# A change to a kernel

A Trainium2 kernel in raw Bass. Each change is traced through the code before it is run; then its result is given, and at the end why.

## The inputs

From the reference program:

~~~python
D_MODEL = 1024
BATCH = 1
SEQ = 2048
DEPTH = 1
DEC_BATCH = 8
DEC_SEQ = 16
PAST_LEN = 256
CHUNK = 64
LEFT_CHUNKS = 8
LEFT_CONTEXT = LEFT_CHUNKS * CHUNK
MIX_WIDTH = D_MODEL
HEAD_DIM = 64
ATT_WIDTH = MIX_WIDTH // 2
RWKV_WIDTH = MIX_WIDTH - ATT_WIDTH
ATT_HEADS = ATT_WIDTH // HEAD_DIM
RWKV_HEADS = RWKV_WIDTH // HEAD_DIM
MAX_REL_DIST = 128
DECAY_LORA = 64
ICLR_LORA = 64
RMS_EPS = 1e-6
GN_EPS = 64e-5
ATT_COLS = 4 * ATT_WIDTH
RWKV_SHIFT_COLS = 3 * RWKV_WIDTH + DECAY_LORA + ICLR_LORA
IN_COLS = ATT_COLS + RWKV_SHIFT_COLS + RWKV_WIDTH
kernel_name = 'hymba_chunkattn_rwkv7_stream_step'
F32 = jnp.float32
_drawn_inputs = setup_inputs
def setup_inputs(seed: int = 0) -> dict:
    key = jax.random.key(seed)
    ks = jax.random.split(key, 24)
    n = lambda i, shape: jax.random.normal(ks[i], shape, F32)
    win = min(LEFT_CONTEXT, PAST_LEN)
    return {
        'x_prompt': n(0, (BATCH, SEQ, D_MODEL)),
        'x_sample': n(1, (DEC_BATCH, DEC_SEQ, D_MODEL)),
        'cache_attn_k': n(2, (DEPTH, DEC_BATCH, ATT_HEADS, win, HEAD_DIM)),
        'cache_attn_v': n(3, (DEPTH, DEC_BATCH, ATT_HEADS, win, HEAD_DIM)),
        'state_rwkv_wkv': 0.1 * n(4, (DEPTH, DEC_BATCH, RWKV_HEADS, HEAD_DIM, HEAD_DIM)),
        'state_rwkv_shift': n(5, (DEPTH, DEC_BATCH, 1, RWKV_SHIFT_COLS)),
        'norm_gain': 1.0 + 0.05 * n(6, (DEPTH, D_MODEL)),
        'w_in': n(7, (DEPTH, D_MODEL, IN_COLS)) * D_MODEL ** -0.5,
        'q_norm_gain': 1.0 + 0.05 * n(8, (DEPTH, HEAD_DIM)),
        'k_norm_gain': 1.0 + 0.05 * n(9, (DEPTH, HEAD_DIM)),
        'rel_pos_bias': 0.1 * n(10, (DEPTH, ATT_HEADS, 2 * MAX_REL_DIST + 1)),
        'shift_mix': jax.random.uniform(ks[11], (DEPTH, RWKV_SHIFT_COLS), F32),
        'decay_base': jax.random.uniform(ks[12], (DEPTH, RWKV_WIDTH), F32, -6.0, -1.0),
        'decay_lora_up': 0.1 * n(13, (DEPTH, DECAY_LORA, RWKV_WIDTH)),
        'iclr_base': 0.1 * n(14, (DEPTH, RWKV_WIDTH)),
        'iclr_lora_up': n(15, (DEPTH, ICLR_LORA, RWKV_WIDTH)) * ICLR_LORA ** -0.5,
        'key_remove_scale': 0.85 + 0.05 * n(16, (DEPTH, RWKV_WIDTH)),
        'key_iclr_scale': 1.0 + 0.05 * n(17, (DEPTH, RWKV_WIDTH)),
        'bonus_scale': 0.1 * n(18, (DEPTH, RWKV_HEADS, HEAD_DIM)),
        'out_norm_gain': 1.0 + 0.05 * n(19, (DEPTH, RWKV_WIDTH)),
        'out_norm_bias': 0.01 * n(20, (DEPTH, RWKV_WIDTH)),
        'w_out': n(21, (DEPTH, MIX_WIDTH, D_MODEL)) * MIX_WIDTH ** -0.5,
    }
def setup_inputs(seed=0):
    import zlib
    import numpy as np
    out = dict(_drawn_inputs(seed))
    spreads = {}
    factors = {'q_norm_gain': 8.0, 'rel_pos_bias': 8.0, 'out_norm_gain': 3.085, 'out_norm_bias': 23.124}
    for name, (base, spread) in spreads.items():
        noise = np.random.default_rng([zlib.crc32(name.encode()), seed]).standard_normal(out[name].shape)
        drawn = base * np.exp(spread * noise) if base else spread * noise
        out[name] = __import__('jax').numpy.asarray(drawn.astype(out[name].dtype))
    for name, factor in factors.items():
        out[name] = (out[name] * factor).astype(out[name].dtype)
    return out
~~~

## The kernel

This version passes the check below. Parts that the changes do not touch are left out, as marked.

~~~python
import math
from contextlib import ExitStack
import concourse.bass as bass
from concourse import mybir
F32 = mybir.dt.float32
F32R = mybir.dt.float32r
ACT = mybir.ActivationFunctionType
ALU = mybir.AluOpType
AX_X = mybir.AxisListType.X
P = 128
D = 1024
KT = D // P
# ... lines 13 to 16 left out
TILES = 16
DEC = TILES
NS, SL = 8, 16
PAST = 256
SLOTS = 5
WIN = SLOTS * P
NEAR = 2 * P
FAR = WIN - NEAR
# ... lines 25 to 31 left out
def wait(eng, sem, value):
    if isinstance(value, int) and value <= 0:
        return
    eng.wait_ge(sem, value)
# ... lines 36 to 54 left out
class Shared:
    def __init__(self, nc, ctx):
        self.nc = nc
        self.base = (nc.sbuf_base + 31) // 32 * 32
        ctx.enter_context(nc.sbuf_tensor("slab", [P, SHARED_W], F32))
        def sem(name):
            return ctx.enter_context(nc.semaphore("n_" + name))
# ... lines 62 to 74 left out
        self.gate_w = [self.place("gate_w_" + n, [P, 2, KT, AW], AT_X + i * KT * D, F32R) for i, n in enumerate(("hi", "lo"))]
        self.gate_x = [self.place("gate_x_" + n, [P, KT, P], AT_GATE_X + i * D, F32R) for i, n in enumerate(("hi", "lo"))]
        self.out_w = [self.place("out_w_" + n, [P, KT, D], AT_X + i * KT * D, F32R) for i, n in enumerate(("hi", "lo"))]
# ... lines 78 to 82 left out
RING = SLOTS + 1
GAIN_AT, QK_GAIN_AT, FAR_AT, K_GAIN_AT, ATT_CONST_W = 0, KT, KT + 2, KT + 2 + H, KT + 2 + H + HD
def attention_phase(nc, io, shared):
    with ExitStack() as ctx:
        def sb(name, shape, dt=F32):
            return ctx.enter_context(nc.sbuf_tensor("a_" + name, shape, dt))
# ... lines 89 to 92 left out
        def bank(name, n=1):
            return ctx.enter_context(nc.psum_tensor("a_ps_" + name, [P, n * 512], F32))
        QKV = 3 * AW
        NP = 4
        OLD = WIN - P
        PAIR_W = 2 * WIN
# ... lines 99 to 103 left out
        x_hi, x_lo = ([sb(f"x_{n}0", [P, KT, P], F32R), at(f"x_{n}1", [P, KT, P], AT_XT + (2 + i) * D, F32R)]
                      for i, n in enumerate(("hi", "lo")))
        stage = at("stage", [P, 3 * QKV], AT_TEMP)
        w_raw = [stage[:, i * QKV:(i + 1) * QKV] for i in range(3)]
        probs = [stage[:, i * PAIR_W:(i + 1) * PAIR_W].rearrange("p (e w) -> p e w", e=2) for i in range(2)]
        pT = stage[:, 2 * PAIR_W:3 * PAIR_W].rearrange("p (e j n) -> p e j n", e=2, j=SLOTS)
        ident = sb("ident", [P, P])
        consts = sb("consts", [P, ATT_CONST_W])
        gainT, k_gain = consts[:, GAIN_AT:GAIN_AT + KT], consts[:, K_GAIN_AT:K_GAIN_AT + HD]
        old_bias, new_bias = sb("old_bias", [P, H, OLD]), sb("new_bias", [P, H, P])
        qk, qk_sq_out = (at(n, [P, 2, AW], AT_TEMP + 3 * QKV + i * 2 * AW) for i, n in enumerate(("qk", "qk_sq")))
        k_out = sb("k_out", [P, AW])
        qT = sb("qT", [P, NP, P])
        kT = sb("kT", [P, NP, RING, P])
        v = sb("v", [P, RING, AW])
        oT, o_tok = sb("oT", [P, NP, P]), sb("o", [P, H, HD])
        small = sb("small", [P, 80])
        sumsq, logms, rstd, eps = (small[:, i:i + 1] for i in range(4))
        neg_max = [small[:, 4 + 2 * i:6 + 2 * i] for i in range(2)]
        row_sum = [small[:, 8 + 8 * i:16 + 8 * i] for i in range(2)]
        row_inv = small[:, 24:32]
        qk_ss, qk_rstd = small[:, 32:48], small[:, 48:64]
# ... lines 126 to 131 stand in the diff
        w_hi_ready, w_lo_ready = sem("w_hi_ready"), sem("w_lo_ready")
        x_loaded = [sem(f"x_loaded{i}") for i in range(2)]
        x_sumsq, x_logms, x_rstd, x_scaled = sem("x_sumsq"), sem("x_logms"), sem("x_rstd"), sem("x_scaled")
        x_turned, xT_ready, xT_stored = sem("x_turned"), sem("xT_ready"), sem("xT_stored")
# ... lines 136 to 139 left out
        qk_turned, qkT_ready = sem("qk_turned"), sem("qkT_ready")
        new_scored, scored, biased, max_ready = sem("new_scored"), sem("scored"), sem("biased"), sem("max_ready")
        p_ready, p_turned, pT_ready, pv_done = sem("p_ready"), sem("p_turned"), sem("pT_ready"), sem("pv_done")
        oT_ready, o_turned = sem("oT_ready"), sem("o_turned")
        inv_ready, out_ready, out_stored = sem("inv_ready"), sem("out_ready"), sem("out_stored")
# ... lines 145 to 147 left out
        block = ctx.enter_context(nc.Block())
        def x_rows(n):
            return xs if n == DEC else xp[n * P:(n + 1) * P, :]
        def first_slot(t):
# ... lines 152 to 162 stand in the diff
                wait(sp, x_turned, 2 * (n - 1))
                sp.dma_start(x_tok[n % 2][:], x_rows(n)).then_inc(x_loaded[n % 2], 16)
            def load_w(k):
                wait(sp, w_lo_ready, k - 2)
                sp.dma_start(w_raw[k % 3], io["w_in"][0, k * P:(k + 1) * P, 0:QKV]).then_inc(w_loaded[k % 3], 16)
            def store_xT(n):
                sp.wait_ge(xT_ready, 2 * n + 2)
# ... lines 170 to 178 left out
            def store_o(t):
                sp.wait_ge(out_ready, t + 1)
                sp.dma_start(io["o_att"][t * P:(t + 1) * P, :], o_tok[:].rearrange("p h d -> p (h d)")).then_inc(out_stored, 16)
            def load_for_projection():
                sp.wait_ge(xT_stored, 16 * (TILES + 1))
                sp.dma_start(shared.raw[0][:].rearrange("p k n -> p (k n)"), io["w_shift"][0]).then_inc(shared.shift_w_loaded[0], 16)
                sp.wait_ge(x_turned, 2 * (DEC + 1))
                sp.wait_ge(proj_ready, 3 * TILES)
# ... lines 187 to 201 left out
            sp.dma_start(old_bias[:, :, FAR:OLD], io["near_bias"][:, :, 0:P]).then_inc(bias_loaded, 16)
# ... lines 203 to 206 left out
            for t in range(TILES):
# ... lines 208 to 218 left out
            sp.wait_ge(qkT_ready, 2 * (DEC + 1))
# ... lines 220 to 223 left out
            store_o(TILES - 1)
# ... lines 225 to 227 left out
            sp.wait_ge(xT_stored, 16 * (TILES + 1))
            sp.wait_ge(out_stored, 16 * TILES)
        @block.gpsimd
        def _(pool):
            nc.gpsimd.memset(ident[:], 0.0).then_inc(ident_zero, 1)
            pool.wait_ge(ident_zero, 1)
            nc.gpsimd.affine_select(out=ident[:], in_=ident[:], compare_op=ALU.not_equal, fill=1.0, base=0,
# ... lines 235 to 254 left out
            nc.gpsimd.tensor_tensor(old_bias[:, :, FAR:OLD], old_bias[:, :, FAR:OLD], far, ALU.subtract).then_inc(bias_less, 1)
# ... lines 256 to 260 left out
            for t in range(TILES):
# ... lines 262 to 271 left out
        def _(act):
            act.preload_act_table_set(ACT_TABLES)
            def norm_stats(n):
                act.wait_ge(x_loaded[n % 2], 16 * (n // 2 + 1))
                wait(act, xT_ready, 2 * n)
# ... lines 277 to 287 left out
            def split_hi(n):
                act.wait_ge(xT_ready, 2 * n + 2)
                wait(act, proj_ready, 3 * (n - 1))
                nc.scalar.activation(x_hi[n % 2][:], xT[:], ACT.Copy).then_inc(x_hi_ready, 1)
            def split_w(k):
                act.wait_ge(w_loaded[k % 3], 16 * (k // 3 + 1))
                nc.scalar.activation(w_hi[:, k, :], w_raw[k % 3], ACT.Copy).then_inc(w_hi_ready, 1)
            def product(n, g):
                return ps_s[:, g * 512:(g + 1) * 512] if n == 0 else ps_proj[:]
            def read_qk(n, g):
                act.wait_ge(proj_ready, 3 * n + g + 1)
                wait(act, qk_turned, 2 * (n - 1) + g + 1)
                if n > 12 and g == 1:
                    act.wait_ge(k_kept, n - 12)
                nc.scalar.activation(qk[:, g, :], product(n, g), ACT.Copy).then_inc(proj_read, 1)
            def read_v(n):
                act.wait_ge(proj_ready, 3 * n + 3)
                wait(act, pv_done, NP * (n - 1))
                nc.scalar.activation(v[:, n % RING, :], product(n, 2), ACT.Copy).then_inc(proj_read, 1)
            def square_qk(n, g):
                act.wait_ge(proj_read, 3 * n + g + 1)
                wait(act, qk_summed, n)
                nc.scalar.activation(qk_sq_out[:, g, :], qk[:, g, :], ACT.Square).then_inc(qk_sq, 1)
# ... lines 311 to 316 left out
            def read_qT(n):
                act.wait_ge(qk_turned, 2 * n + 1)
                wait(act, scored, NP * n)
                nc.scalar.activation(qT[:], ps_turn[:].rearrange("p (c n) -> p c n", c=NP), ACT.Copy,
                                     scale=consts[:, QK_GAIN_AT:QK_GAIN_AT + 1]).then_inc(qkT_ready, 1)
            def read_kT(n):
                act.wait_ge(qk_turned, 2 * n + 2)
                wait(act, scored, NP * (n - 1))
                nc.scalar.activation(kT[:, :, n % RING, :], ps_turn[:].rearrange("p (c n) -> p c n", c=NP), ACT.Copy,
                                     scale=consts[:, QK_GAIN_AT + 1:QK_GAIN_AT + 2]).then_inc(qkT_ready, 1)
            def exps(t, c):
                s, lo = NP * t + c, first_slot(t)
                act.wait_ge(max_ready, s + 1)
                if c == 0:
                    wait(act, inv_ready, t - 1)
                for e in range(2):
                    nc.scalar.activation(probs[s % 2][:, e, lo * P:WIN], probs[s % 2][:, e, lo * P:WIN], ACT.Exp,
# ... lines 334 to 351 stand in the diff
                nc.scalar.activation(oT[:], ps_out[:].rearrange("p (c n) -> p c n", c=NP), ACT.Copy).then_inc(oT_ready, 1)
            act.wait_ge(consts_loaded, 16)
            norm_stats(0)
            split_hi(0)
# ... lines 356 to 358 left out
            for k in range(2, KT):
                split_w(k)
                if k == 5:
                    split_hi(1)
            read_qk(0, 0)
            read_qk(0, 1)
            square_qk(0, 0)
            square_qk(0, 1)
            read_v(0)
            qk_stats(0)
# ... lines 369 to 398 stand in the diff
        def _(dve):
            def norm_x(n):
                dve.wait_ge(x_rstd, n + 1)
                nc.vector.tensor_scalar(x_tok[n % 2][:], x_tok[n % 2][:], rstd, None, ALU.mult).then_inc(x_scaled, 1)
            def read_xT(n, j):
                dve.wait_ge(x_turned, 2 * n + j + 1)
                if j == 0:
                    wait(dve, x_hi_ready, n)
                    wait(dve, x_lo_ready, n)
                    wait(dve, xT_stored, 16 * n)
                    dve.wait_ge(x_sumsq, n + 1)
                gain = gainT[:, 4 * j:4 * j + 4].rearrange("p (k o) -> p k o", o=1).broadcast_to([P, 4, P])
                nc.vector.tensor_tensor(xT[:, 4 * j:4 * j + 4, :], ps_turn[:].rearrange("p (k n) -> p k n", k=4),
                                        gain, ALU.mult).then_inc(xT_ready, 1)
# ... lines 413 to 415 left out
            def sum_qk(n):
                dve.wait_ge(qk_sq, 2 * n + 2)
                wait(dve, qk_rstd_ready, n)
                nc.vector.tensor_reduce(qk_ss, qk_sq_out[:].rearrange("p g (h d) -> p (g h) d", h=H), AX_X,
                                        ALU.add).then_inc(qk_summed, 1)
            def scale_qk(n):
                dve.wait_ge(qk_rstd_ready, n + 1)
                r = qk_rstd.rearrange("p (g o) -> p g o", o=1).broadcast_to([P, 2 * H, HD])
                x = qk[:].rearrange("p g (h d) -> p (g h) d", h=H)
                nc.vector.tensor_tensor(x, x, r, ALU.mult).then_inc(qk_scaled, 1)
# ... lines 426 to 433 stand in the diff
                                                   in1=old_bias[:, 2 * c:2 * c + 2, lo * P:OLD], op0=ALU.mult, op1=ALU.add)
                nc.vector.scalar_tensor_tensor(out=out[:, :, OLD:WIN], in0=ps_new, scalar=SCALE,
                                               in1=new_bias[:, 2 * c:2 * c + 2, :], op0=ALU.mult,
                                               op1=ALU.add).then_inc(biased, 1)
                dve.wait_ge(biased, s + 1)
                nc.vector.tensor_reduce(neg_max[s % 2], out[:, :, lo * P:WIN], AX_X, ALU.max, negate=True).then_inc(max_ready, 1)
            def invert(t):
                dve.wait_ge(p_ready, 2 * NP * (t + 1))
                wait(dve, out_ready, t)
                nc.vector.reciprocal(row_inv, row_sum[t % 2]).then_inc(inv_ready, 1)
            def normalise(t):
# ... lines 445 to 448 left out
                nc.vector.tensor_tensor(o_tok[:], ps_turn[:].rearrange("p (h d) -> p h d", h=H), inv,
                                        ALU.mult).then_inc(out_ready, 1)
# ... lines 451 to 453 left out
            read_xT(0, 0)
            read_xT(0, 1)
# ... lines 456 to 458 left out
            for k in range(2, KT):
                split_w(k)
                if k in (3, 4):
                    read_xT(1, k - 3)
            sum_qk(0)
            scale_qk(0)
            dve.wait_ge(bias_ready, 2)
            for t in range(TILES):
                more = t + 2 <= DEC
                bias_and_max(t, 0)
                if t > 0:
# ... lines 470 to 485 stand in the diff
        @block.tensor
# ... lines 487 to 499 stand in the diff
                last.then_inc(x_turned, 1)
            def first_projection():
                pe.wait_ge(x_hi_ready, 1)
                pe.wait_ge(x_lo_ready, 1)
                for k in range(KT):
                    pe.wait_ge(w_lo_ready, k + 1)
                    for g in range(3):
                        for i, (a, w) in enumerate(((x_hi, w_hi), (x_hi, w_lo), (x_lo, w_hi))):
                            mm = nc.tensor.matmul(ps_s[:, g * 512:(g + 1) * 512], a[0][:, k, :], w[:, k, g * AW:(g + 1) * AW],
# ... lines 509 to 511 left out
                    if k in (2, 4):
                        turn_x(1, k // 2 - 1)
            def projection(n):
                for g in range(3):
                    for k in range(KT):
                        for i, (a, w) in enumerate(((x_hi, w_hi), (x_hi, w_lo), (x_lo, w_hi))):
                            if k == 0 and i == 0:
                                if g == 0:
                                    pe.wait_ge(x_hi_ready, n + 1)
                                    pe.wait_ge(x_lo_ready, n + 1)
                                if n > 1 or g > 0:
                                    pe.wait_ge(proj_read, 3 * n + g)
                            mm = nc.tensor.matmul(ps_proj[:], a[n % 2][:, k, :], w[:, k, g * AW:(g + 1) * AW],
                                                  start=(k == 0 and i == 0), stop=(k == KT - 1 and i == 2))
                            if k == KT - 1 and i == 2:
                                mm.then_inc(proj_ready, 1)
# ... lines 528 to 538 stand in the diff
            def scores(t, c):
                s, lo = NP * t + c, first_slot(t)
                if c == 0:
                    pe.wait_ge(qkT_ready, 2 * t + 2)
                    if t == 0:
                        pe.wait_ge(proj_read, 3)
                wait(pe, biased, s)
                def product(e, a, b, out):
                    half, r = slice(e * HD, (e + 1) * HD), ring(t, a)
                    return nc.tensor.matmul(out, qT[half, c, :], kT[half, c, r:r + b - a, :].rearrange("p j n -> p (j n)"),
                                            start=True, stop=True)
# ... lines 550 to 580 stand in the diff
                for j in range(lo, SLOTS):
                    for e in range(2):
                        h = 2 * c + e
                        mm = nc.tensor.matmul(ps_out[e * HD:(e + 1) * HD, c * P:(c + 1) * P],
                                              v[:, ring(t, j), h * HD:(h + 1) * HD], pT[:, e, j, :],
                                              start=(j == lo), stop=(j == SLOTS - 1))
# ... lines 587 to 593 stand in the diff
            pe.wait_ge(ident_ready, 1)
            turn_x(0, 0)
            turn_x(0, 1)
            first_projection()
            ahead = projection(1)
# ... lines 599 to 649 stand in the diff
def shape_constants():
    import numpy as np
    p = np.arange(P)[:, None]
    c = np.arange(P)[None, :]
    s = p % HD
    t = np.arange(HD)[None, :]
    out = {"ident": p == c, "head_ones": p // HD == c // HD, "head_of": p // HD == np.arange(2)[None, :],
# ... lines 657 to 676 left out
SHIFT_TILES = SHIFT_COLS // P
GT = 4
def rwkv_projection_phase(nc, io, shared):
    with ExitStack() as ctx:
        def sb(name, shape, dt=F32):
            return ctx.enter_context(nc.sbuf_tensor("j_" + name, shape, dt))
# ... lines 683 to 696 left out
        w_hi, w_lo = weights("hi", 0), weights("lo", 1)
        w_raw, xT = shared.raw, shared.shift_x
        x_hi, x_lo = ([at(f"x_{n}{i}", [P, KT, GT, P], AT_X + (2 * m + 1 - i) * GT * D, F32R) for i in range(2)] for m, n in enumerate(("hi", "lo")))
# ... lines 700 to 705 left out
        ps = [ctx.enter_context(nc.psum_tensor(f"j_ps{i}", [P, GT * P], F32)) for i in range(2)]
# ... lines 707 to 782 left out
        def _(act):
            def split_w(b):
                act.wait_ge(w_loaded[b % 2], 16 * (b // 2 + 1))
                nc.scalar.activation(w_hi[b], w_raw[b % 2][:], ACT.Copy).then_inc(w_hi_ready, 1)
            def split_x(g, k):
# ... lines 788 to 793 left out
                nc.scalar.activation(x_hi[g % 2][:, k, 0:n, :], xT[:, 0:n, k, :], ACT.Copy).then_inc(x_hi_ready, 1)
# ... lines 795 to 798 left out
            def split_gate_w(i):
# ... lines 800 to 803 left out
                nc.scalar.activation(gate_hi[:, 0, 2 * i:2 * i + 2, :], w_raw[0][:].rearrange("p k n -> p (k n)").rearrange("p (k n) -> p k n", k=2),
                                     ACT.Copy).then_inc(shared.gate_w_hi, 1)
            def split_gate_x():
                act.wait_ge(shared.gate_x_loaded[0], 16)
                nc.scalar.activation(gate_x_hi[:], w_raw[1][:], ACT.Copy).then_inc(shared.gate_x_hi, 1)
# ... lines 809 to 815 left out
            for g in range(GROUPS + 1):
                for c, j, i in blocks(g):
# ... lines 818 to 823 left out
                    if g > 0:
                        before = i * 2 + j - SHIFT_TILES
                        act.wait_ge(parted[before % 2], before // 2 + 1)
                    nc.scalar.activation(part[j][:, 0:1], last_cols[:, c, (g + 1) % 2:(g + 1) % 2 + 1], ACT.Copy, scale=share)
                    nc.scalar.activation(part[j][:, 1:1 + n], ps[j][:, 0:n], ACT.Copy, scale=share)
                    last = nc.scalar.activation(last_cols[:, c, g % 2:g % 2 + 1], ps[j][:, n - 1:n], ACT.Copy)
                    if g == GROUPS:
                        now, before = by_stream(ps[j][:, n:], SL), by_stream(part[j][:, 1 + n:], SL + 1)
                        nc.scalar.activation(before[:, :, 0], shift_in[:, c, 1:], ACT.Copy, scale=share)
                        nc.scalar.activation(before[:, :, 1:], now, ACT.Copy, scale=share)
                        last = nc.scalar.activation(last_cols[:, c, 2:], now[:, :, SL - 1], ACT.Copy)
# ... lines 835 to 837 left out
                    elif g > 0:
# ... lines 839 to 906 left out
    while any(a is not None for a in at):
        i = min((a, i) for i, a in enumerate(at) if a is not None)[1]
        at[i] = next(runs[i], None)
def rwkv_phase(nc, io, shared):
    with ExitStack() as ctx:
        def sb(name, shape, dt=F32):
            return ctx.enter_context(nc.sbuf_tensor("r_" + name, shape, dt))
# ... lines 914 to 968 left out
        def bank(name):
            return ctx.enter_context(nc.psum_tensor("r_ps_" + name, [P, 512], F32))
        ps_job = [bank("job0"), bank("job1")]
        ps_w, ps_q, ps_s = bank("w"), bank("q"), bank("s")
# ... lines 973 to 976 left out
        ident = const("ident")
# ... lines 978 to 1107 left out
        def _(sp):
# ... lines 1109 to 1173 left out
            def back(t, u, mode):
                if mode == "s":
                    yield 20
                    sp.wait_ge(state_ready, NCH * TILES)
# ... lines 1178 to 1186 left out
            sp.wait_ge(o_stored, 64 * (TILES + 1))
            for j in range(2):
                sp.wait_ge(gate_stored[j], 16 * (TILES + 1))
# ... lines 1190 to 1266 left out
        def _(act):
# ... lines 1268 to 1289 left out
            def front(t, u, mode):
# ... lines 1291 to 1308 left out
                for name, buf in (("v_tok", v_tok), ("v_swap", v_swap), ("k_tok", k_swap), ("b_tok", b_tok)):
                    if name == "k_tok":
                        yield 14
                        ps, read = written(act, t, "bonus")
                        nc.scalar.activation(bonus[u][:], ps[:, 0:2 * UNITS].rearrange("p (m o) -> p m o", o=2)[:, :, 0], ACT.Copy).then_inc(read, 1)
                    yield {"v_tok": 9.5, "v_swap": 9.6, "k_tok": 22.9, "b_tok": 24.1}[name]
                    ps, read = written(act, t, name)
                    nc.scalar.activation(buf[u][:].rearrange("p m d -> p (m d)"), ps[:], ACT.Copy).then_inc(read, 1)
            def back(t, u, mode):
                for l in range(LEVELS[mode] - 1):
# ... lines 1319 to 1321 left out
                    nc.scalar.activation(y_mat[u][:].rearrange("p m n -> p (m n)"), ps_q[:], ACT.Copy).then_inc(y_ready, 1)
                for n in range(NCH):
                    yield CHAIN_AT[n] + 0.7
                    act.wait_ge(rhs_written, 2 * t + n + 1)
                    nc.scalar.activation(rhs[:, units_of(n)].rearrange("p m d -> p (m d)"), ps_rhs[:, cols_of(n)], ACT.Copy).then_inc(rhs_ready, 1)
# ... lines 1327 to 1329 left out
                    nc.scalar.activation(u_tok[:, units_of(n)].rearrange("p m d -> p (m d)"), ps_w[:, cols_of(n)], ACT.Copy).then_inc(u_ready, 1)
# ... lines 1331 to 1340 left out
            def split_x(t):
                act.wait_ge(gate_x_loaded[t % 2], 16 * (t // 2 + 1))
                wait(act, gate_written, 2 * t)
                nc.scalar.activation(x_hi[:], x_raw[t % 2][:], ACT.Copy).then_inc(x_hi_ready, 1)
            def copy_gates(t, j):
                act.wait_ge(gate_written, 2 * t + 1 + j)
                wait(act, gate_stored[j], 16 * t)
                nc.scalar.activation(gate_out[j][:], ps_gate[:], ACT.Copy).then_inc(gate_copied, 1)
# ... lines 1349 to 1355 left out
            def first_gates(t, u, mode):
                if t == 0:
                    for i in range(4, len(gate_blocks)):
# ... lines 1359 to 1361 left out
                        nc.scalar.activation(w_hi[:, j, ks, :], gate_block(x_raw[i % 2][:]), ACT.Copy).then_inc(w_hi_ready, 1)
# ... lines 1363 to 1367 left out
            def out(t, u, mode):
                for k in out_blocks(t):
# ... lines 1370 to 1373 left out
                    nc.scalar.activation(out_hi[:, k, :], x_raw[k % 2][:].rearrange("p k n -> p (k n)"), ACT.Copy).then_inc(shared.out_w_hi, 1)
# ... lines 1375 to 1381 left out
        def _(dve):
# ... lines 1383 to 1450 left out
            def back(t, u, mode):
# ... lines 1452 to 1465 left out
                if mode == "p":
                    for n in range(NCH):
# ... lines 1468 to 1470 left out
                        nc.vector.tensor_tensor(state[:], state[:], ps_s[:, cols_of(n)].rearrange("p (c d) -> p c d", c=PAIRS),
# ... lines 1472 to 1486 left out
                if mode == "s":
# ... lines 1488 to 1490 left out
                    for n in range(NCH):
                        dve.wait_ge(dec_written, n + 1)
                        now = slice(n * NB, (n + 1) * NB)
                        for i, ps in enumerate((ps_s, ps_q)):
# ... lines 1495 to 1540 left out
        def _(pe):
# ... lines 1542 to 1544 left out
            def turn_two(t, name, src, name_swap, src_swap):
                ps, done = free_bank(t, name)
                ps_swap, done_swap = free_bank(t, name_swap)
                for n, c in all_units:
                    for g in range(2):
                        last = nc.tensor.matmul(ps[half(g), cols(n, c)], src[half(g), c, chunk(n)], ident[half(g), half(g)],
                                                start=True, stop=True)
                    for g in range(2):
                        last_swap = nc.tensor.matmul(ps_swap[half(1 - g), cols(n, c)], src_swap[half(g), c, chunk(n)], ident[half(g), half(g)],
# ... lines 1554 to 1598 left out
            def back(t, u, mode):
# ... lines 1600 to 1604 left out
                def from_key(n, c):
                    for g in range(2):
                        nc.tensor.matmul(ps_s[half(g), cols(n, c)], k_swap[u][half(1 - g), unit(n, c), :], v_swap[u][half(1 - g), unit(n, c), :],
# ... lines 1608 to 1654 left out
                def solve(n):
                    for c in range(PAIRS):
                        if n == 0:
                            value(0, 1, c, ps_rhs)
                        elif mode == "p":
# ... lines 1660 to 1672 left out
                for n in range(NCH):
# ... lines 1674 to 1692 left out
                    if mode == "p":
                        for c in range(PAIRS):
                            for g in range(2):
                                last = nc.tensor.matmul(ps_s[half(g), cols(n, c)], b_tok[u][half(g), unit(n, c), :], u_tok[half(g), unit(n, c), :],
# ... lines 1697 to 1701 left out
                if mode == "s":
# ... lines 1703 to 1705 left out
                    for n in range(NCH):
# ... lines 1707 to 1709 left out
                        for tok, of, swap in ((k_swap, v_of, True), (b_tok, u_of, False)):
                            for c in range(PAIRS):
                                ps, at = (ps_s, ps_q)[c // 2], slice((c % 2) * NB * HD, (c % 2 + 1) * NB * HD)
# ... lines 1713 to 1742 left out
def output_phase(nc, io, shared):
    with ExitStack() as ctx:
        def sb(name, shape, dt=F32):
            return ctx.enter_context(nc.sbuf_tensor("o_" + name, shape, dt))
        def sem(name):
            return ctx.enter_context(nc.semaphore("o_" + name))
        DK = PAST // P
        DW = PAST + P
# ... lines 1751 to 1756 left out
        z_hi, z_lo = ([at(f"z_{n}{i}", [P, KT, P], AT_W + (3 * m + i) * D, F32R) for i in range(3)] for m, n in enumerate(("hi", "lo")))
        x_tok, y_tok = ([at(f"{n}{i}", [P, D], AT_W + (6 + 2 * m + i) * D) for i in range(2)] for m, n in enumerate(("x", "y")))
        ident = sb("ident", [P, P])
# ... lines 1760 to 1764 left out
        probs, pT = sb("probs", [P, DW]), sb("pT", [P, DK + 1, P])
# ... lines 1766 to 1771 left out
        ps_s = ctx.enter_context(nc.psum_tensor("o_ps_s", [P, 512], F32))
# ... lines 1773 to 1781 left out
        scored, biased, max_ready, p_ready = sem("scored"), sem("biased"), sem("max_ready"), sem("p_ready")
        inv_ready, head_inv_ready = sem("inv_ready"), sem("head_inv_ready")
        p_turned, pT_ready, pv_done = sem("p_turned"), sem("pT_ready"), sem("pv_done")
# ... lines 1785 to 1850 left out
        def _(pool):
            nc.gpsimd.memset(ident[:], 0.0).then_inc(ident_zero, 1)
            pool.wait_ge(ident_zero, 1)
            nc.gpsimd.affine_select(out=ident[:], in_=ident[:], compare_op=ALU.not_equal, fill=1.0, base=0,
# ... lines 1855 to 1858 left out
        def _(act):
# ... lines 1860 to 1862 left out
            def z_high(n):
                act.wait_ge(z_turned, n + 1)
                wait(act, y_summed, 2 * (n - 2))
                nc.scalar.activation(z_hi[n % 3][:].rearrange("p k n -> p (k n)"), ps_zT[:], ACT.Copy).then_inc(z_hi_ready, 1)
            def exps(b):
                act.wait_ge(max_ready, b + 1)
                wait(act, inv_ready, b)
                nc.scalar.activation(probs[:], probs[:], ACT.Exp, bias=neg_max, accum_out=row_sum).then_inc(p_ready, 1)
            def read_pT(b):
                act.wait_ge(p_turned, b + 1)
                wait(act, pv_done, b)
                nc.scalar.activation(pT[:], ps_s[:, 0:DW].rearrange("p (s n) -> p s n", n=P), ACT.Copy).then_inc(pT_ready, 1)
# ... lines 1875 to 1879 left out
            for t in range(FIRST, DEC + 1):
# ... lines 1881 to 1883 left out
                if b is not None:
                    exps(b)
                    read_pT(b)
# ... lines 1887 to 1889 left out
        def _(dve):
# ... lines 1891 to 1912 left out
            def bias_and_max(b):
                dve.wait_ge(scored, b + 1)
                wait(dve, p_turned, b)
                nc.vector.scalar_tensor_tensor(out=probs[:, 0:PAST], in0=ps_s[:, 0:PAST], scalar=SCALE,
                                               in1=bias[:, 0:PAST], op0=ALU.mult, op1=ALU.add)
                at = DW - SL - b * SL
                nc.vector.scalar_tensor_tensor(out=probs[:, PAST:DW], in0=ps_s[:, PAST:DW], scalar=SCALE,
                                               in1=bias[:, at:at + P], op0=ALU.mult, op1=ALU.add).then_inc(biased, 1)
                dve.wait_ge(biased, b + 1)
                nc.vector.tensor_reduce(neg_max, probs[:], AX_X, ALU.max, negate=True).then_inc(max_ready, 1)
            def invert(b):
                dve.wait_ge(p_ready, b + 1)
# ... lines 1925 to 1943 left out
            for t in range(FIRST, DEC + 1):
# ... lines 1945 to 1952 left out
                if b is not None:
                    bias_and_max(b)
# ... lines 1955 to 1959 left out
        def _(pe):
            def turn(n):
                pe.wait_ge(z_ready, n + 1)
                wait(pe, z_lo_ready, n)
                for k in range(KT):
                    last = nc.tensor.transpose(ps_zT[:, k * P:(k + 1) * P], z[n % 2][:].rearrange("p g d -> p (g d)")[:, k * P:(k + 1) * P],
                                               ident[:])
# ... lines 1967 to 1974 left out
            def score(b):
# ... lines 1976 to 1978 left out
                wait(pe, pT_ready, b)
                for c in range(PAIRS):
                    lhs = q_blocks[:, b, c, :, :].rearrange("p i q -> p (i q)")
                    nc.tensor.matmul(ps_s[c * G2:(c + 1) * G2, 0:PAST], lhs, k_c[b % 3][:, c, :], start=True, stop=True)
                for c in range(PAIRS):
                    lhs = q_blocks[:, b, c, :, :].rearrange("p i q -> p (i q)")
                    last = nc.tensor.matmul(ps_s[c * G2:(c + 1) * G2, PAST:DW], lhs, knT[:, c, :], start=True, stop=True)
                last.then_inc(scored, 1)
            def turn_probs(b):
                pe.wait_ge(p_ready, b + 1)
                for s in range(DK + 1):
                    last = nc.tensor.transpose(ps_s[:, s * P:(s + 1) * P], probs[:, s * P:(s + 1) * P], ident[:])
                last.then_inc(p_turned, 1)
            def weigh_values(b):
                pe.wait_ge(pT_ready, b + 1)
                wait(pe, o_ready, b)
                for s in range(DK + 1):
                    for c in range(PAIRS):
                        cols = slice(c * P, (c + 1) * P)
                        vs = v_c[b % 3][:, s, cols] if s < DK else v_n[:, cols]
                        last = nc.tensor.matmul(ps_o[c * G2:(c + 1) * G2, 0:P], pT[:, s, c * G2:(c + 1) * G2], vs,
                                                start=(s == 0), stop=(s == DK))
                last.then_inc(pv_done, 1)
# ... lines 2002 to 2011 left out
            for t in range(FIRST, DEC + 1):
                pe.wait_ge(z_lo_ready, t + 1)
                for j in range(2):
                    wait(pe, y_ready, 2 * (t - 2) + j + 1)
                    for k in range(KT):
                        products(t, j, k)
                        if j == 0 and k == 1 and stream_of(t - 1) is not None:
                            weigh_values(stream_of(t - 1))
# ... lines 2020 to 2023 left out
                        if j == 1 and k == 5 and stream_of(t) is not None:
                            turn_probs(stream_of(t))
_INS = ["x_prompt", "x_sample", "w_in", "w_out"]
_OUTS = [("y_prompt", (1, TILES * P, D)), ("y_sample", (NS, SL, D)),
# ... lines 2028 to 2103 left out
~~~

## The check

Each version is built for the chip and then run in the instruction-level simulator with its race detector on. The run must end, and the outputs must be finite and agree with the reference within bounds. A version can fail by a data race, a semaphore race, a deadlock, NaN or inf, wrong values, a read of memory that it has not written, or a refusal by the build. The simulator fills memory that was never written with NaN and refuses most reads of bytes that still belong to an earlier tile.

## Change 1, to the kernel above

~~~diff
--- before.py
+++ after.py
@@ -126,6 +126,7 @@
         ps_proj, ps_s, ps_p, ps_turn, ps_out = bank("proj"), bank("s", 3), bank("p", 2), bank("turn"), bank("out")
         ps_old = ps_s[:, 0:2 * OLD].rearrange("p (e n) -> p e n", e=2)
         ps_new = ps_s[:, 2 * OLD:2 * WIN].rearrange("p (e n) -> p e n", e=2)
+        ps_newest = ps_turn[:, 0:2 * P].rearrange("p (e n) -> p e n", e=2)
         consts_loaded, bias_loaded, bias_less, bias_ready = sem("consts_loaded"), sem("bias_loaded"), sem("bias_less"), sem("bias_ready")
         ident_zero, ident_ready, eps_ready, mask_zero = sem("ident_zero"), sem("ident_ready"), sem("eps_ready"), sem("mask_zero")
         w_loaded = [sem(f"w_loaded{i}") for i in range(3)]
@@ -152,11 +153,6 @@
             return max(SLOTS - 1 - t, 0)
         def ring(t, j):
             return (t - (SLOTS - 1) + j) % RING
-        def turns_before(t, c):
-            s = NP * t + c
-            return s if t < 1 else NP + 3 * (s - NP)
-        def before(t, c):
-            return (t, c - 1) if c else (t - 1, NP - 1)
         @block.sync
         def _(sp):
             def load_x(n):
@@ -334,18 +330,13 @@
                                          bias=neg_max[s % 2][:, e:e + 1],
                                          accum_out=row_sum[t % 2][:, 2 * c + e:2 * c + e + 1]).then_inc(p_ready, 1)
             def read_pT(t, c):
-                s, lo, n = NP * t + c, first_slot(t), turns_before(t, c)
+                s, lo = NP * t + c, first_slot(t)
+                act.wait_ge(p_turned, s + 1)
                 wait(act, pv_done, s)
                 if lo < SLOTS - 1:
-                    for e in range(2):
-                        act.wait_ge(p_turned, n + e + 1)
-                        nc.scalar.activation(pT[:, e, lo:SLOTS - 1, :],
-                                             ps_p[:, e * 512 + lo * P:(e + 1) * 512].rearrange("p (j n) -> p j n", n=P),
-                                             ACT.Copy).then_inc(pT_ready, 1)
-                    n += 2
-                act.wait_ge(p_turned, n + 1)
-                nc.scalar.activation(pT[:, :, SLOTS - 1, :], ps_p[:, 0:2 * P].rearrange("p (e n) -> p e n", e=2),
-                                     ACT.Copy).then_inc(pT_ready, 1)
+                    nc.scalar.activation(pT[:, :, lo:SLOTS - 1, :].rearrange("p e j n -> p e (j n)"),
+                                         ps_p[:].rearrange("p (e n) -> p e n", e=2)[:, :, lo * P:OLD], ACT.Copy)
+                nc.scalar.activation(pT[:, :, SLOTS - 1, :], ps_newest, ACT.Copy).then_inc(pT_ready, 1)
             def read_oT(t):
                 act.wait_ge(pv_done, NP * (t + 1))
                 wait(act, o_turned, t)
@@ -369,30 +360,35 @@
             read_qT(0)
             read_kT(0)
             for t in range(TILES):
+                more = t + 2 <= DEC
                 if t > 0:
                     read_v(t)
-                    read_pT(t - 1, NP - 1)
-                exps(t, 0)
-                if t + 2 <= DEC:
+                    read_kT(t)
+                else:
+                    read_qk(1, 0)
+                if more:
                     norm_stats(t + 2)
                 if t > 0:
+                    read_pT(t - 1, 3)
+                exps(t, 0)
+                if t > 0:
+                    read_qk(t + 1, 0)
                     read_oT(t - 1)
-                read_qk(t + 1, 0)
                 read_pT(t, 0)
                 exps(t, 1)
                 square_qk(t + 1, 0)
                 read_qk(t + 1, 1)
+                square_qk(t + 1, 1)
+                if more:
+                    split_hi(t + 2)
                 read_pT(t, 1)
-                square_qk(t + 1, 1)
                 exps(t, 2)
                 qk_stats(t + 1)
-                if t + 2 <= DEC:
-                    split_hi(t + 2)
+                read_qT(t + 1)
                 read_pT(t, 2)
-                read_qT(t + 1)
                 exps(t, 3)
-                read_kT(t + 1)
             read_v(DEC)
+            read_kT(DEC)
             read_pT(TILES - 1, NP - 1)
             read_oT(TILES - 1)
         @block.vector
@@ -426,8 +422,7 @@
             def bias_and_max(t, c):
                 s, lo = NP * t + c, first_slot(t)
                 out = probs[s % 2]
-                if s >= 2:
-                    dve.wait_ge(p_turned, turns_before(*before(t, c)))
+                wait(dve, p_turned, s - 1)
                 dve.wait_ge(scored, s + 1)
                 if lo * P < OLD:
                     nc.vector.scalar_tensor_tensor(out=out[:, :, lo * P:OLD], in0=ps_old[:, :, lo * P:OLD], scalar=SCALE,
@@ -470,16 +465,16 @@
                     invert(t - 1)
                 if more:
                     norm_x(t + 2)
+                if more:
+                    read_xT(t + 2, 0)
                 bias_and_max(t, 1)
+                if more:
+                    read_xT(t + 2, 1)
+                bias_and_max(t, 2)
+                sum_qk(t + 1)
+                scale_qk(t + 1)
                 if t > 0:
                     normalise(t - 1)
-                if more:
-                    read_xT(t + 2, 0)
-                bias_and_max(t, 2)
-                if more:
-                    read_xT(t + 2, 1)
-                sum_qk(t + 1)
-                scale_qk(t + 1)
                 bias_and_max(t, 3)
             invert(TILES - 1)
             normalise(TILES - 1)
@@ -487,13 +482,12 @@
         def _(pe):
             def turn_x(n, j):
                 pe.wait_ge(x_scaled, n + 1)
-                if j == 1:
-                    pe.wait_ge(xT_ready, 2 * n + 1)
-                elif n == 1:
-                    pe.wait_ge(xT_ready, 2)
-                elif n > 1:
-                    pe.wait_ge(qkT_ready, 2 * (n - 1))
-                    wait(pe, out_ready, n - 2)
+                if n > 1:
+                    wait(pe, pT_ready, NP * (n - 2) + j)
+                    if n == 2 and j == 0:
+                        pe.wait_ge(qkT_ready, 2)
+                elif n + j > 0:
+                    pe.wait_ge(xT_ready, 2 * n + j)
                 for k in range(4):
                     last = nc.tensor.transpose(ps_turn[:, k * P:(k + 1) * P],
                                                x_tok[n % 2][:, (4 * j + k) * P:(4 * j + k + 1) * P], ident[:])
@@ -528,11 +522,12 @@
                             yield
             def turn_qk(n, g):
                 pe.wait_ge(qk_scaled, n + 1)
-                if g == 1:
-                    pe.wait_ge(qkT_ready, 2 * n + 1)
+                if n == 0:
+                    pe.wait_ge(xT_ready, 4) if g == 0 else pe.wait_ge(qkT_ready, 1)
                 else:
-                    pe.wait_ge(xT_ready, 2 * min(n + 2, DEC + 1))
-                    wait(pe, out_ready, n - 1)
+                    pe.wait_ge(pT_ready, NP * (n - 1) + 2 + g)
+                    if g == 0:
+                        wait(pe, out_ready, n - 1)
                 for c in range(NP):
                     last = nc.tensor.transpose(ps_turn[:, c * P:(c + 1) * P], qk[:, g, c * P:(c + 1) * P], ident[:])
                 last.then_inc(qk_turned, 1)
@@ -550,31 +545,29 @@
                 product(0, SLOTS - 1, SLOTS, ps_new[:, 0, :]).then_inc(new_scored, 1)
                 cut = next((j for j in range(lo + 1, SLOTS - 1) if ring(t, j) == 0), SLOTS - 1)
                 for a, b in ((lo, cut), (cut, SLOTS - 1)):
-                    for e in range(2):
+                    for e in (1, 0):
                         if a < b:
                             product(e, a, b, ps_old[:, e, a * P:b * P])
                 pe.wait_ge(new_scored, s + 1)
                 product(1, SLOTS - 1, SLOTS, ps_new[:, 1, :]).then_inc(scored, 1)
             def turn_probs(t, c):
-                s, lo, n = NP * t + c, first_slot(t), turns_before(t, c)
-                if lo < SLOTS - 1:
-                    wait(pe, pT_ready, n)
-                    for e in range(2):
-                        pe.wait_ge(p_ready, 2 * s + e + 1)
-                        for j in range(lo, SLOTS - 1):
-                            last = nc.tensor.transpose(ps_p[:, e * 512 + j * P:e * 512 + (j + 1) * P],
-                                                       probs[s % 2][:, e, j * P:(j + 1) * P], ident[:])
-                        last.then_inc(p_turned, 1)
-            def turn_newest(t, c):
-                s, lo, n = NP * t + c, first_slot(t), turns_before(t, c)
+                s, lo = NP * t + c, first_slot(t)
                 pe.wait_ge(p_ready, 2 * s + 2)
-                wait(pe, pT_ready, n + 1 if lo < SLOTS - 1 else n)
+                wait(pe, pT_ready, s)
                 for e in range(2):
-                    last = nc.tensor.transpose(ps_p[:, e * P:(e + 1) * P], probs[s % 2][:, e, WIN - P:WIN], ident[:])
+                    for j in range(lo, SLOTS):
+                        if j < SLOTS - 1:
+                            nc.tensor.transpose(ps_p[:, e * 512 + j * P:e * 512 + (j + 1) * P], probs[s % 2][:, e, j * P:(j + 1) * P], ident[:])
+                if c < 2 and t + 2 <= DEC:
+                    pe.wait_ge(xT_ready, 2 * (t + 2) + c + 1)
+                elif c >= 2:
+                    pe.wait_ge(qkT_ready, 2 * (t + 1) + c - 1)
+                for e in range(2):
+                    last = nc.tensor.transpose(ps_newest[:, e, :], probs[s % 2][:, e, OLD:WIN], ident[:])
                 last.then_inc(p_turned, 1)
             def weigh_values(t, c):
                 lo = first_slot(t)
-                pe.wait_ge(pT_ready, turns_before(t, c) + (3 if lo < SLOTS - 1 else 1))
+                pe.wait_ge(pT_ready, NP * t + c + 1)
                 if c == 0:
                     pe.wait_ge(proj_read, 3 * (t + 1))
                     wait(pe, oT_ready, t)
@@ -587,7 +580,7 @@
                 mm.then_inc(pv_done, 1)
             def turn_o(t):
                 pe.wait_ge(oT_ready, t + 1)
-                pe.wait_ge(qkT_ready, 2 * (t + 2))
+                pe.wait_ge(pT_ready, min(NP * (t + 1) + 2, NP * TILES))
                 for c in range(NP):
                     last = nc.tensor.transpose(ps_turn[:, c * P:(c + 1) * P], oT[:, c, :], ident[:])
                 last.then_inc(o_turned, 1)
@@ -599,51 +592,42 @@
             def fill(n):
                 for _ in range(n):
                     next(ahead, None)
-            fill(20)
+            fill(3 * KT)
             turn_qk(0, 0)
             turn_qk(0, 1)
             for t in range(TILES):
                 more = t + 2 <= DEC
-                scores(t, 0)
                 if t > 0:
                     ahead = projection(t + 1)
-                    fill(7)
+                if t > 0:
+                    turn_qk(t, 1)
+                    weigh_values(t - 1, 2)
                     turn_probs(t - 1, 3)
-                    fill(7)
-                    turn_newest(t - 1, 3)
-                    fill(6)
+                scores(t, 0)
+                fill(24 if t > 0 else 12)
+                if more:
+                    turn_x(t + 2, 0)
+                scores(t, 1)
+                if t > 0:
                     weigh_values(t - 1, 3)
-                scores(t, 1)
-                fill(4)
                 turn_probs(t, 0)
-                fill(8)
-                turn_newest(t, 0)
+                fill(24 if t > 0 else 12)
+                if more:
+                    turn_x(t + 2, 1)
+                scores(t, 2)
+                weigh_values(t, 0)
+                turn_probs(t, 1)
+                fill(12)
                 if t > 0:
                     turn_o(t - 1)
-                fill(8)
-                weigh_values(t, 0)
-                if more:
-                    turn_x(t + 2, 0)
-                scores(t, 2)
-                fill(8)
-                turn_probs(t, 1)
-                fill(5)
-                turn_newest(t, 1)
-                if more:
-                    turn_x(t + 2, 1)
-                fill(4)
+                scores(t, 3)
                 weigh_values(t, 1)
-                scores(t, 3)
-                fill(5)
+                turn_qk(t + 1, 0)
                 turn_probs(t, 2)
-                fill(5)
-                turn_newest(t, 2)
-                turn_qk(t + 1, 0)
-                fill(5)
-                turn_qk(t + 1, 1)
-                weigh_values(t, 2)
+                fill(12)
+            turn_qk(DEC, 1)
+            weigh_values(TILES - 1, 2)
             turn_probs(TILES - 1, 3)
-            turn_newest(TILES - 1, 3)
             weigh_values(TILES - 1, 3)
             turn_o(TILES - 1)
 WIDTHS = (4, 8, 16, 32, 64)
~~~

### Trace

1. Hunks, in order:
   - `ps_newest`, a 256-column view of bank `ps_turn`, is new.
   - `turns_before` and `before` go.
   - `read_pT` is now two copies and one `pT_ready` per step.
   - The ACT order moves `read_kT`, `read_qT`, `read_pT`, `split_hi` and the squares.
   - `bias_and_max` waits for `p_turned` at s-1.
   - In the DVE order, `read_xT` moves ahead of `normalise`.
   - `turn_x`, `turn_qk` and `turn_o` get new bank waits.
   - `scores` swaps e.
   - `turn_probs` absorbs `turn_newest`.
   - The PE order and its fills are rewritten.

2. Operands. `ps_newest` is 256 of 512 fp32 columns, reshaped [P,2,128]; `pT[:, :, SLOTS-1, :]` is [P,2,128]. The old-slot copy takes `ps_p` viewed [P,2,512] from `lo*P` to OLD=512, and `pT` merged over (j n), a contiguous merge of (4-lo)*128 columns. Shapes agree. That copy reads two banks at once; the Trainium skill states that one instruction may read several PSUM banks. The output is SBUF fp32. These operands are legal.

3. The first copy in `read_pT` has no increment. Can `weigh_values` read it too early? The increment rides on the second copy, and the Trainium skill gives ScalarE a strict FIFO queue with engine-attached updates firing on completion. So `pe.wait_ge(pT_ready, NP * t + c + 1)` covers both. The overwrite of `pT` waits `pv_done` s, which is the previous product. The question closes.

4. Counts. Each step now gives one `p_turned` and one `pT_ready`, 64 in all. `bias_and_max` at s=2 waits `p_turned` 1, that is step 0, the last user of `probs[0]`; at s=63 it waits 62, step 61. Right. `ps_p` is rewritten after `wait(pe, pT_ready, s)`, when step s-1 has been read.

5. Bank `ps_turn` now has many tenants. Before the loop: `turn_x(0,1)` waits `xT_ready` 1, `turn_x(1,0)` waits 2, `turn_x(1,1)` waits 3, `turn_qk(0,0)` waits 4, `turn_qk(0,1)` waits `qkT_ready` 1. At t=0, `turn_x(2,0)` has `pT_ready` 0, an empty wait, but the special line waits `qkT_ready` 2, so `read_kT(0)` is over.

6. Middle trip, t=5, in PE order:
   - `turn_qk(5,1)` waits `pT_ready` 19, so newest (4,2) has been read.
   - newest (4,3) waits `qkT_ready` 12, after `read_kT(5)`.
   - `turn_x(7,0)` waits `pT_ready` 20.
   - newest (5,0) waits `xT_ready` 15.
   - `turn_x(7,1)` waits `pT_ready` 21.
   - newest (5,1) waits `xT_ready` 16.
   - `turn_o(4)` waits `pT_ready` 22.
   - `turn_qk(6,0)` waits `pT_ready` 22 and `out_ready` 5, which is `normalise(4)`.
   - newest (5,2) waits `qkT_ready` 13, which is `read_qT(6)`.

   Each tenant waits for the reader of the one before.

7. Last trip, t=15. There is no `turn_x`. newest (15,0) follows newest (14,3) and skips the `xT_ready` wait; does anything hold it? `wait(pe, pT_ready, s)` with s=60 does. newest (15,1) has 61. After the loop `turn_qk(16,1)` waits 63, newest (15,3) waits `qkT_ready` 34, and `turn_o(15)` waits min(66,64)=64. All of these counts are reachable.

8. Projection fills. One projection has 3*8*3=72 steps. For n=1: 24 before the loop, then four times 12 in t=0, giving 72. For later n: 24+24+12+12=72. The g=1 start of n=1 waits `proj_read` 4, given by `read_qk(1,0)`, first in ACT's t=0 and needing only `proj_ready` 4 and `qk_turned` 1. No product is dropped.

9. Deadlock, t=0. `turn_x(2,0)` needs `x_scaled` 3, from `norm_x(2)` after `bias_and_max(0,0)`; `norm_stats(2)` precedes `exps(0,0)`. `turn_probs(0,0)` needs `xT_ready` 5, and DVE does `read_xT(2,0)` straight after `norm_x(2)`. `turn_x(2,1)` needs `pT_ready` 1, free on ACT. The g=2 fill needs `proj_read` 5: `read_qk(1,1)` follows `exps(0,1)`, whose scores were issued earlier. `turn_qk(1,0)` needs `qk_scaled` 2, after `qk_stats(1)` behind `exps(0,2)`; `scores(0,2)` was earlier. `read_qT(1)` needs `scored` 4, issued before `turn_qk(1,0)`. No cycle.

10. Deadlock, t=1 and onward. `turn_probs(t-1,3)` waits for `read_kT(t)`, which needs `proj_ready` 3t+3 for `read_v(t)` before it (72 fills done) and `turn_qk(t,1)`, issued just before. `read_oT(t-1)` needs `pv_done` 4t: `weigh_values(t-1,3)` follows `scores(t,1)`, which needs `biased` 4t+1 only. `turn_qk(t+1,0)` needs `out_ready` t: `normalise(t-1)` follows `scale_qk(t+1)` on DVE, and `turn_o(t-1)` is already issued. `turn_probs(t,2)` needs `read_qT(t+1)`, ahead of `read_pT(t,2)` on ACT. At the tail `read_kT(16)` gets `qk_turned` 34 before `turn_probs(15,3)` needs it. This also closes.

11. `scores` with e reversed. The Trainium skill warns that different row tiles must not write one bank at the same time. The order is new e=0 in bank 2, old e=1 in bank 1, old e=0 in bank 0, then new e=1 in bank 2 after `pe.wait_ge(new_scored, s + 1)`. A split window repeats banks 1 and 0, each by its own row half. No bank is shared at the same time.

12. Ring buffers. `read_kT(t)` moved later; its slot last served window t-2, covered by `scored` 4(t-1). `read_v` covers window t-2 by `pv_done` 4(t-1). `qT` is rewritten after `scored` 4(t+1). `qk` and `qk_sq_out` keep their `qk_turned`, `k_kept` and `qk_summed` waits.

13. The moved `norm_stats` and `read_xT`. The rest of `norm_stats` and the SP loop are left out. `read_xT` waits `xT_stored`, and now comes before `normalise(t-1)`. A cycle would need SP to store o(t-1) before xT(t+1); the printed lines do not show that order. Other users of the deleted helpers in omitted lines cannot be seen either.

14. Weighing: every printed bank handover, count and queue order closes. The riskiest new access is newest (15,0) in `ps_turn` with no x turn before it, closed by `wait(pe, pT_ready, s)`. The remaining risk is in the unseen SP and Pool order. The forecast is a pass.

Verdict before the run: it passes the check (chance of passing: 85 in 100).

### Result

The version passed the check. It also gave the right result on a Trainium2 chip.

## Why change 1 passed

A near version failed with a data race:

~~~text
PsumBankConflict: PSUM bank conflict (core 0): DVE READ(a_ps_s) and the earlier PE WRITE(a_ps_s) both use PSUM bank 3, partitions 0-31, and nothing orders them: the earlier instruction is PE instruction #142 and engine DVE is only synchronized with PE instructions through #140.
Prior Instruction I-2481 :  PE Matmult out=[dt.float32@a_ps_s_set+1408:[[1536, 128], [1, 128]]] in=[dt.float32@a_ident_set:[[128, 128], [1, 128]], dt.float32@a_stage_75_set+1152:[[4608, 128], [1, 128]]] start_tensor_calc=True stop_tensor_calc=True is_transpose=True tile_size=(128, 128) tile_position=(0, 0)  update:S[a_p_turned]++1
[cut]
~~~

From that version to this one (the hunks that bear on the fault; 5 others are left out):

~~~diff
--- before.py
+++ after.py
@@ -127,5 +127,5 @@
         ps_old = ps_s[:, 0:2 * OLD].rearrange("p (e n) -> p e n", e=2)
         ps_new = ps_s[:, 2 * OLD:2 * WIN].rearrange("p (e n) -> p e n", e=2)
-        ps_newest = ps_s[:, 2 * WIN:2 * WIN + 2 * P].rearrange("p (e n) -> p e n", e=2)
+        ps_newest = ps_turn[:, 0:2 * P].rearrange("p (e n) -> p e n", e=2)
         consts_loaded, bias_loaded, bias_less, bias_ready = sem("consts_loaded"), sem("bias_loaded"), sem("bias_less"), sem("bias_ready")
         ident_zero, ident_ready, eps_ready, mask_zero = sem("ident_zero"), sem("ident_ready"), sem("eps_ready"), sem("mask_zero")
@@ -482,10 +483,10 @@
             def turn_x(n, j):
                 pe.wait_ge(x_scaled, n + 1)
-                if j == 1:
-                    pe.wait_ge(xT_ready, 2 * n + 1)
-                elif n == 1:
-                    pe.wait_ge(xT_ready, 2)
-                elif n > 1:
-                    pe.wait_ge(qkT_ready, 2 * (n - 1))
+                if n > 1:
+                    wait(pe, pT_ready, NP * (n - 2) + j)
+                    if n == 2 and j == 0:
+                        pe.wait_ge(qkT_ready, 2)
+                elif n + j > 0:
+                    pe.wait_ge(xT_ready, 2 * n + j)
                 for k in range(4):
                     last = nc.tensor.transpose(ps_turn[:, k * P:(k + 1) * P],
@@ -522,9 +523,10 @@
             def turn_qk(n, g):
                 pe.wait_ge(qk_scaled, n + 1)
-                if g == 1:
-                    pe.wait_ge(qkT_ready, 2 * n + 1)
+                if n == 0:
+                    pe.wait_ge(xT_ready, 4) if g == 0 else pe.wait_ge(qkT_ready, 1)
                 else:
-                    pe.wait_ge(xT_ready, 2 * min(n + 2, DEC + 1))
-                    wait(pe, out_ready, n - 1)
+                    pe.wait_ge(pT_ready, NP * (n - 1) + 2 + g)
+                    if g == 0:
+                        wait(pe, out_ready, n - 1)
                 for c in range(NP):
                     last = nc.tensor.transpose(ps_turn[:, c * P:(c + 1) * P], qk[:, g, c * P:(c + 1) * P], ident[:])
@@ -555,6 +557,12 @@
                 for e in range(2):
                     for j in range(lo, SLOTS):
-                        to = ps_newest[:, e, :] if j == SLOTS - 1 else ps_p[:, e * 512 + j * P:e * 512 + (j + 1) * P]
-                        last = nc.tensor.transpose(to, probs[s % 2][:, e, j * P:(j + 1) * P], ident[:])
+                        if j < SLOTS - 1:
+                            nc.tensor.transpose(ps_p[:, e * 512 + j * P:e * 512 + (j + 1) * P], probs[s % 2][:, e, j * P:(j + 1) * P], ident[:])
+                if c < 2 and t + 2 <= DEC:
+                    pe.wait_ge(xT_ready, 2 * (t + 2) + c + 1)
+                elif c >= 2:
+                    pe.wait_ge(qkT_ready, 2 * (t + 1) + c - 1)
+                for e in range(2):
+                    last = nc.tensor.transpose(ps_newest[:, e, :], probs[s % 2][:, e, OLD:WIN], ident[:])
                 last.then_inc(p_turned, 1)
             def weigh_values(t, c):
@@ -573,6 +581,5 @@
             def turn_o(t):
                 pe.wait_ge(oT_ready, t + 1)
-                pe.wait_ge(xT_ready, 2 * min(t + 4, DEC + 1))
-                pe.wait_ge(qkT_ready, 2 * (t + 2))
+                pe.wait_ge(pT_ready, min(NP * (t + 1) + 2, NP * TILES))
                 for c in range(NP):
                     last = nc.tensor.transpose(ps_turn[:, c * P:(c + 1) * P], oT[:, c, :], ident[:])
~~~

The newest-window transposes needed a bank where every reader of the previous tenant is awaited. In the near version `ps_newest` was `ps_s[:, 2 * WIN:2 * WIN + 2 * P]`, columns 1280 to 1535, while `ps_new` holds 1024 to 1279: one 512-column bank. For c below 3, PE issues `scores` for the next step before `turn_probs` of the current one, so DVE, released by `scored`, can read `ps_new` while PE transposes into that bank.

The message shows PE writing column 1408, which is e=1 of that view, from stage column 1152, which is `probs[0]`, e=1, newest slot. DVE is synchronized only through #140, not #142. The DVE read is likely the `ps_new` operand of the following `bias_and_max`.

The rule comes from the message and the PSUM skill page: two engines on one bank and quadrant need an order, even at disjoint columns.

Here `ps_newest` lies in `ps_turn`. DVE reads that bank too, but `pe.wait_ge(xT_ready, 2 * (t + 2) + c + 1)` or the `qkT_ready` wait precedes each newest write except (15,0) and (15,1), and `turn_x`, `turn_qk` and `turn_o` wait for `pT_ready`. Where no x turn remains, `wait(pe, pT_ready, s)` holds the newest write.

The trace in hindsight. The forecast was right. Steps 5 to 7 decided it by following every tenant of `ps_turn`; recounted, 19, 12, 20, 15, 21, 16, 22, 22, 13, then 63, 34 and 64 all hold, and so do step 8's 72 products. Step 14 names newest (15,0) as riskiest; the near version's run points instead to the choice of bank, which steps 5 to 7 cover without naming the `ps_s` alternative. Step 13 rested on left-out lines of `norm_stats`, SP and Pool; the pass settles its doubt about a cycle and about unseen users of the deleted helpers for this build. Steps 9 and 10 do not discuss `split_hi(t + 2)` moved before `read_pT(t, 1)`; the run shows no deadlock there.

To carry over. When a PSUM scratch view moves to another bank, list every engine that reads or writes any column of that bank and check a wait between each neighbouring pair, since disjoint columns do not separate TensorE from VectorE. Then check that the new waits match the new issue order on every engine.
